# A change to a kernel

A Trainium2 kernel in raw Bass. Each change is traced through the code before it is run; then its result is given, and at the end why.

## The inputs

From the reference program:

~~~python
D_MODEL = 1024
BATCH = 1
SEQ = 256
DEPTH = 2
N_A_LAYERS = max(1, DEPTH // 2)
N_B_LAYERS = DEPTH - N_A_LAYERS
DIFF_HEADS = 8
DIFF_QK_DIM = 64
DIFF_V_DIM = 2 * DIFF_QK_DIM
T5_BUCKETS = 32
T5_MAX_DISTANCE = 128
MLA_HEADS = 16
MLA_QK_NOPE = 128
MLA_QK_ROPE = 64
MLA_V_DIM = 128
MLA_Q_LORA = 512
MLA_KV_LORA = 256
ROPE_BASE = 10000.0
D_FF = 2816
CONV_WIDTH = 3
PLE_DIM = 256
Q_BLOCK = 128
RMS_EPS = 1e-6
NEG_INF = -1e30
POS_OFFSET_MAX = 1024
GRID_W = 64
CTX_LEN = 256
N_MIXERS = 2
HEAD_DIM = 64
NORM_EPS = 1e-6
ATTN_SCALE = HEAD_DIM ** -0.5
A_HEADS = 16
A_KV_HEADS = 4
A_GROUP = A_HEADS // A_KV_HEADS
A_WIDTH = A_HEADS * HEAD_DIM
A_KV_WIDTH = A_KV_HEADS * HEAD_DIM
A_IN = 2 * A_WIDTH + 2 * A_KV_WIDTH
ROPE_THETA = 10000.0
ROPE_AXIS_DIM = HEAD_DIM // 2
ROPE_HALF = ROPE_AXIS_DIM // 2
B_HEADS = 16
B_WIDTH = B_HEADS * HEAD_DIM
B_IN = 4 * B_WIDTH
WIN_R = 8
WIN_C = 16
N_A_LAYERS_2 = (DEPTH + N_MIXERS - 1) // N_MIXERS
N_B_LAYERS_2 = DEPTH // N_MIXERS
def setup_inputs(seed=0):
    out = dict(first_inputs(seed))
    for name, value in second_inputs(seed + 1).items():
        if name != "x":
            out[name + "_2"] = value
    return out
def setup_inputs(seed=0):
    import zlib
    import numpy as np
    out = dict(_drawn_inputs(seed))
    spreads = {}
    factors = {'a_lam_k1': 8.0,
     'a_lam_q2': 8.0,
     'kv_norm': 4.726,
     'ckv_norm': 4.801,
     'k_nope_norm': 8.0,
     'k_pe_norm': 8.0,
     'b_cq_norm': 8.0,
     'b_q_nope_norm': 8.0,
     'b_q_pe_norm': 8.0,
     'ffn_conv_b': 3.682,
     'ple_norm': 6.194,
     'ctx_2': 4.431,
     'norm_g_2': 8.0,
     'b_mod_2': 8.0,
     'a_q_norm_g_2': 8.0,
     'a_k_norm_g_2': 8.0,
     'b_rpb_2': 64.0,
     'final_norm_g_2': 7.911}
    for name, (base, spread) in spreads.items():
        noise = np.random.default_rng([zlib.crc32(name.encode()), seed]).standard_normal(out[name].shape)
        drawn = base * np.exp(spread * noise) if base else spread * noise
        out[name] = __import__('jax').numpy.asarray(drawn.astype(out[name].dtype))
    for name, factor in factors.items():
        out[name] = (out[name] * factor).astype(out[name].dtype)
    return out
~~~

## The kernel

This version passes the check below. Parts that the changes do not touch are left out, as marked.

~~~python
import math
from contextlib import ExitStack
import numpy as np
import concourse.bass as bass
from concourse import mybir
F32 = mybir.dt.float32
F32R = mybir.dt.float32r
BF16 = mybir.dt.bfloat16
I32 = mybir.dt.int32
ACT = mybir.ActivationFunctionType
ALU = mybir.AluOpType
AX = mybir.AxisListType.X
# ... lines 13 to 16 left out
FF = 2816
FT = FF // P
# ... lines 19 to 26 left out
PLAIN = 16
CHUNKS = 8
GROUPS = 4
# ... lines 30 to 36 left out
START = {}
# ... lines 38 to 109 left out
def program(nc, x_tok, wst, wmod, vec, cst, x_t, ctx_t, p_t, pos, pos4, tab, rpb, lam4, grow, y_t):
    with ExitStack() as ctx:
        def sb(name, shape, dt=F32):
            return ctx.enter_context(nc.sbuf_tensor(name, shape, dt))
        def sem(name):
            return ctx.enter_context(nc.semaphore(name))
# ... lines 116 to 128 left out
        HSQ = sb("HSQ", [P, 2, 512])
        HRS = sb("HRS", [P, 2, 512])
# ... lines 131 to 134 left out
        HH = sb("HH", [P, 2, T], F32R)
        HL = sb("HL", [P, 2, T], F32R)
# ... lines 137 to 173 left out
        UB = ATT[:, :, :, :].rearrange("p a b c -> p (a b c)")
        U = [UB[:, 0:516].rearrange("p (a t) -> p a t", a=2), UB[:, 516:1032].rearrange("p (a t) -> p a t", a=2)]
        CB = [UB[:, 1032:1544].rearrange("p (a t) -> p a t", a=2), HSQ[:, 0, :].rearrange("p (a t) -> p a t", a=2)]
        SG = [HRS[:, 0, 0:T], HRS[:, 1, 0:T]]
        HID = [HRS[:, 0, T:2 * T], HRS[:, 1, T:2 * T]]
# ... lines 179 to 209 left out
        PRB = [ATP[:, :, :], RSQ[:, :, :], HSQ[:, :, :]]
# ... lines 211 to 226 left out
        def token_sum(b, n):
            return SM[:, 56 + 8 * (b % 2):56 + 8 * (b % 2) + n]
        def token_scale(b, n):
            return SM[:, 16 + 8 * (b % 2):16 + 8 * (b % 2) + n]
        def flat2(ap, i):
            return ap[:, 2 * i:2 * i + 2, :].rearrange("p n t -> p (n t)")
        def bc(ap, n):
            return ap.unsqueeze(1).broadcast_to([P, n, ap.shape[1]])
        G = [ctx.enter_context(nc.psum_tensor(f"G{i}", [P, 512], F32)) for i in range(2)]
        AA = ctx.enter_context(nc.psum_tensor("A", [P, 2048], F32))
        RO = ctx.enter_context(nc.psum_tensor("R", [P, 1024], F32))
        A = [AA[:, 512 * i:512 * i + 512] for i in range(4)]
        R, O = RO[:, 0:512], RO[:, 512:1024]
        ST = [R, O]
        w_raw = [sem(f"w_raw{i}") for i in range(RAWS)]
        w_hi, w_lo, w_used = sem("w_hi"), sem("w_lo"), sem("w_used")
        bank_free = [sem("bank_free0"), sem("bank_free1")]
        in_vec, in_cst, in_x, in_cx, in_tab, in_p, in_nb, in_lam = (
            sem("in_vec"), sem("in_cst"), sem("in_x"), sem("in_cx"), sem("in_tab"), sem("in_p"), sem("in_nb"),
            sem("in_lam"))
        x_hi, x_lo, x_full = sem("x_hi"), sem("x_lo"), sem("x_full")
        h_upd = sem("h_upd")
        tm_mm, tm_sq, tm_ss, tm_rt, tm_rc, tm_ap, tm_tr, tm_ev, tm_xl, tm_v, in_row = (
            sem("tm_mm"), sem("tm_sq"), sem("tm_ss"), sem("tm_rt"), sem("tm_rc"), sem("tm_ap"), sem("tm_tr"),
            sem("tm_ev"), sem("tm_xl"), sem("tm_v"), sem("in_row"))
        row_sq, row_mm, row_rt, row_ok = sem("row_sq"), sem("row_mm"), sem("row_rt"), sem("row_ok")
        row_tr, row_col = sem("row_tr"), sem("row_col")
        hn_sq, hn_ss, hn_rt, hn_rc, hn_ok, hn_tr = (sem("hn_sq"), sem("hn_ss"), sem("hn_rt"), sem("hn_rc"),
                                                    sem("hn_ok"), sem("hn_tr"))
        rp_mm, rp_a, rp_b, rp_ok = sem("rp_mm"), sem("rp_a"), sem("rp_b"), sem("rp_ok")
        at_s, at_b, at_mx, at_ex, at_rc, at_lm, at_pa, at_p, at_t, at_tc, at_pv, at_g, at_oh, at_o = (
            sem("at_s"), sem("at_b"), sem("at_mx"), sem("at_ex"), sem("at_rc"), sem("at_lm"), sem("at_pa"), sem("at_p"),
            sem("at_t"), sem("at_tc"), sem("at_pv"), sem("at_g"), sem("at_oh"), sem("at_o"))
# ... lines 260 to 266 stand in the diff
                                                      sem("t_near"), sem("t_far"))
        r_dve, r_sin = sem("r_dve"), sem("r_sin")
        l_dve, l_exp, l_ok = sem("l_dve"), sem("l_exp"), sem("l_ok")
        m_zero, m_sil, m_used, m_y, m_tr, m_ok = (sem("m_zero"), sem("m_sil"), sem("m_used"), sem("m_y"), sem("m_tr"),
                                                  sem("m_ok"))
        m_raw = [sem(f"m_raw{i}") for i in range(RMS)]
        sum_step = sem("sum_step")
        r_raw = [sem(f"r_raw{i}") for i in range(2)]
        r_vec = [sem(f"r_vec{i}") for i in range(2)]
        h_sq = sem("h_sq")
        mask_ok = sem("mask_ok")
        z_ok = sem("z_ok")
        fin_sq, out_g, out_p = sem("fin_sq"), sem("out_g"), sem("out_p")
        nb_ok, small_ok, out_t, y_out = sem("nb_ok"), sem("small_ok"), sem("out_t"), sem("y_out")
        ao_x = sem("ao_x")
        in_gain = sem("in_gain")
        in_x2, in_xt, x_sq = sem("in_x2"), sem("in_xt"), sem("x_sq")
        XS = {}
        n = 0
        for name, m in (("l0", 8), ("l0_o", 8), ("ffn0", 8), ("pg0", 8), ("l1", 16),
                        ("ffn1", 8), ("pg1", 8), ("ac", 8), ("a", 8), ("b", 8), ("bc", 8)):
            n += m
            XS[name] = n
        RSW = {}
        n = 0
        SUMMED = {"ffn0": RSQ, "pg0": RSQ, "l1": RSQ, "ac": ATP, "ffn1": RSQ, "pg1": RSQ, "a": RSQ}
        for name, k in (("l0", 0), ("ffn0", 1), ("pg0", 2), ("l1", 3), ("ac", 5), ("ffn1", 4), ("pg1", 6),
                        ("a", 7), ("b", 8), ("bc", 9), ("fin", 10)):
            m = 0 if k == 0 else 1 if name in SUMMED else 4
            RSW[name] = (n, m, k)
            n += m
        SQP = {"pg0": [RSQ[:, 0, :], RSQ[:, 1, :], HSQ[:, 1, :], RSQ[:, 1, :]]}
        for name in ("l1", "pg1", "a"):
# ... lines 300 to 311 left out
        def _(sp):
            def panel(p, slot, freed):
                if freed is not None:
                    sp.wait_ge(w_lo, freed)
# ... lines 316 to 330 left out
            with sp.Fori(1, turns) as i:
# ... lines 332 to 341 left out
        def _(pe):
# ... lines 343 to 356 left out
            def x_come(fresh, k, kt, per=1):
                if isinstance(fresh, list):
# ... lines 359 to 363 left out
            def gemm_unit(u, p, first, kt, x, ncol, width=T, xh=XH, xl=XL, fresh=None, per=1, out=None):
# ... lines 365 to 367 left out
                for c in range(ncol):
                    for k in range(kt):
# ... lines 370 to 375 left out
                        at = x[k] if isinstance(x, list) else x + k
# ... lines 377 to 382 left out
                        if i % PT == PT - 1:
                            m.then_inc(w_used, 1)
# ... lines 385 to 423 left out
            def token_unit(u, x, width, per, fresh=None, midway=None):
# ... lines 425 to 432 left out
                for k in range(kt):
# ... lines 434 to 443 left out
                    if k % per == per - 1 or k == kt - 1:
                        m.then_inc(w_used, 1)
# ... lines 446 to 484 left out
            def head_unit(tag, order, width, ready):
                kt = max(k for _, k in order) + 1
                done = 0
                for n, (c, k) in enumerate(order):
# ... lines 489 to 502 left out
                    if now > done:
                        m.then_inc(w_used, now - done)
# ... lines 505 to 509 left out
            def attention(s, scores, value, filler=0, behind=None, meanwhile=(0, 0), first=0, last=None, ready=()):
                units = attn_units(s)
                width = 1 if s == "l0" else 2
                for n in range(first, len(units) + 3 if last is None else last):
# ... lines 514 to 522 left out
                    def turn():
                        if 2 <= n <= len(units) + 1:
                            nk = units[n - 2][2]
                            a = AU0[s] + n - 2
                            for u, copied in ready:
                                if n - 2 == u:
                                    pe.wait_ge(tm_v, copied)
                            pe.wait_ge(at_p, a + 1)
                            if a >= 1:
                                pe.wait_ge(at_tc, a)
                            for c in range(width):
                                for k in range(nk):
                                    m = nc.tensor.transpose(ST[c][:, k * P:(k + 1) * P],
                                                            PRB[a % 3][:, c, k * P:(k + 1) * P], IDT)
                            m.then_inc(at_t, 1)
                    def values():
                        if n >= 3 and units[n - 3][4]:
                            p, qt, nk, job, last = units[n - 3]
# ... lines 541 to 545 left out
                    if s == "a":
                        turn()
                        values()
                    else:
                        values()
                        turn()
# ... lines 552 to 572 left out
            def first_unit(u, at4):
# ... lines 574 to 577 left out
                for k in range(KD):
# ... lines 579 to 588 left out
                    if k % 2:
                        m.then_inc(w_used, 1)
# ... lines 591 to 629 left out
                    m.then_inc(hn_tr, 1)
            pe.wait_ge(tm_ev, 8)
            pe.wait_ge(tm_v, 4)
            fill(12)
            pe.wait_ge(bias_ok, 1)
            attention("l0", scores_l0, value_l0, 5)
            fill(14)
            heads_turn(0)
            fill(6)
            heads_turn(1)
            fill(6)
            for u in range(4):
                gemm_unit(U0["l0_o"] + u, START["l0_o"] + 2 * u, 0, KD, 8, 2,
                          fresh=[XS["l0_o"] - 4] * 4 + [XS["l0_o"]] * 4 if u == 0 else None)
            turn_modulators(A[0], 1)
            def ffn(layer):
                tag = f"ffn{layer}"
                p0, u0 = START[tag], U0[tag]
                hb = FT * layer
                def hidden(par, pslot, bslot, free, p):
                    pe.wait_ge(bank_free[bslot], free)
                    for c in range(2):
                        take(p + c)
                        for k in range(KD):
                            wh, wl = wtile((pslot + c) % SPL, k)
                            m = mm3(G[bslot][:, c * T:(c + 1) * T], wh, wl, XH[:, k, :], XL[:, k, :],
                                    k == 0, k == KD - 1)
                        m.then_inc(w_used, 1)
                def down(par, pslot, ready, p, first, last):
                    take(p)
                    pe.wait_ge(f_h, ready)
                    for c in range(KD):
# ... lines 662 to 667 stand in the diff
                    for c in range(2):
                        take(p0 + c)
                        for k in ks:
                            x_come(XS[tag], k, KD)
                            wh, wl = wtile((p0 + c) % SPL, k)
                            m = mm3((A[3] if c else G[u0 % 2])[:, 0:T], wh, wl, XH[:, k, :], XL[:, k, :], k == 0, k == KD - 1)
                        if k == KD - 1:
                            m.then_inc(w_used, 1)
                row_stats(tag)
                hidden(1, p0 + 2, (u0 + 1) % 2, (u0 + 1) // 2, p0 + 2)
                def tile(j, i=0):
                    q = p0 + 4 + 3 * (j - 2)
                    hidden(j % 2, q, (u0 + j) % 2, i * 2 + (u0 + j) // 2, i * 12 + q)
                    down(j % 2, q + 2, i * 4 + (hb + j - 1), i * 12 + (q + 2), j == 2, False)
                if layer == 0:
                    pe.wait_ge(m_ok, 1)
                v0 = CHUNKS // 2 * layer
                def modulated(buf, turn, start=False, stop=False):
                    pe.wait_ge(r_vec[buf], turn + (v0 + 1))
                    pe.wait_ge(r_raw[buf], turn * 16 + 16 * (v0 + 1))
                    modulate(SV[:, buf, :], buf, start, stop)
                for j in range(2, 7):
                    tile(j)
                modulated(0, 0, start=True)
                with pe.Fori(0, 3) as i:
                    tile(7, i)
                    tile(8, i)
                    modulated(1, i)
                    tile(9, i)
                    tile(10, i)
                    modulated(0, i + 1)
                tile(19)
# ... lines 700 to 702 left out
                down(0, p0 + 64, hb + FT - 1, p0 + 64, False, False)
                down(1, p0 + 65, hb + FT, p0 + 65, False, True)
# ... lines 705 to 741 left out
            for u, (name, g, kt, panels) in enumerate(TOKEN):
                if u == len(TOKEN) - 1:
# ... lines 744 to 746 left out
                    attention("l1", scores_l1, value_l1, last=2)
# ... lines 748 to 779 left out
            def gemm_wide(tag, n, fresh=None, u0=0):
                for u in range(u0, n):
# ... lines 782 to 797 left out
            def wide_unit(u, fresh, at4, at6):
                name, g, end = WIDE[u]
                for k in range(KD):
# ... lines 801 to 810 left out
                    if k % 2:
                        m.then_inc(w_used, 1)
# ... lines 813 to 856 left out
            for u in gemm_wide("a_z", 8):
# ... lines 858 to 861 left out
                elif u == 6:
                    pe.wait_ge(tm_ev, TBLOCKS + 12)
                    pe.wait_ge(rp_ok, RP["a_k"] + 2)
                    attention("a", scores_a, value_a, last=2)
            first_o = head_unit("a_o", [(0, k) for k in range(KD)], 2 * T, lambda k: pe.wait_ge(at_o, 2 * k + 2))
            attention("a", scores_a, value_a, first=2, last=4)
# ... lines 868 to 884 left out
            for u in range(5, 8):
                part_o(u, bank(U0["a_o"] + u)[:, T:512], 8).then_inc(w_used, 1)
# ... lines 887 to 896 left out
            def value_unit(g, midway=None):
                for k in range(KD):
# ... lines 899 to 907 left out
                    if k % 2:
                        m.then_inc(w_used, 1)
# ... lines 910 to 925 left out
            def first_scores():
                pe.wait_ge(tm_v, TVALS + 8)
                attention("b", scores_b, value_b, last=2)
# ... lines 929 to 938 left out
            for c in range(2):
# ... lines 940 to 944 left out
                m.then_inc(w_used, 1)
# ... lines 946 to 949 left out
        def _(dv):
# ... lines 951 to 957 left out
            def split_lo(p, slot, raw):
                dv.wait_ge(w_hi, p + 1)
                v.tensor_tensor(WL[:, slot, :], RAW[:, raw, :], WH[:, slot, :].bitcast(F32),
                                ALU.subtract).then_inc(w_lo, 1)
            def ahead(p):
                while nxt[0] < min(p + SPL, NPAN):
                    split_lo(nxt[0], nxt[0] % SPL, nxt[0] % RAWS)
                    nxt[0] += 1
            def used(p):
                dv.wait_ge(w_used, p)
# ... lines 968 to 973 left out
            def x_rest(src, gain, xb, n, k0=0):
                for k in range(k0, n):
                    xn[0] += 1
                    dv.wait_ge(x_hi, xn[0])
                    at = xb[k] if isinstance(xb, list) else xb + k
                    v.scalar_tensor_tensor(XL[:, at, :], src[:, k, :], col(gain, k),
                                           XH[:, at, :].bitcast(F32), ALU.mult, ALU.subtract).then_inc(x_lo, 1)
            def two(u):
                return G[u % 2][:, :].rearrange("p (a t) -> p a t", a=2)
            def evac(u, end, dst, buf):
                used(end)
                v.tensor_tensor(dst, two(u), bc(RST[:, buf, :], 2), ALU.mult).then_inc(bank_free[u % 2], 1)
            def evac_plain(u, end, dst):
                used(end)
# ... lines 988 to 994 left out
            def scaled(s, n):
# ... lines 996 to 1002 left out
                if s == "l0":
                    p0, p1 = PRB[a % 3][:, 0, 0:nk * P], PRB[a % 3][:, 1, 0:nk * P]
                    v.tensor_scalar(p1, p1, rc[:, 1:2], LAM, ALU.mult, ALU.mult).then_inc(at_lm, 1)
                    dv.wait_ge(at_lm, a + 1)
                    v.scalar_tensor_tensor(p0, p0, rc[:, 0:1], p1, ALU.mult, ALU.add).then_inc(at_p, 1)
# ... lines 1008 to 1012 left out
            def attention(s, bias, take_out=None, first=0, last=None, done=0):
                units = attn_units(s)
                for n in range(first, len(units) + 4 if last is None else last):
# ... lines 1016 to 1047 left out
            link(v.tensor_tensor(TD, TAB3, PREV3, ALU.subtract))
            for i in range(3):
# ... lines 1050 to 1052 left out
                if i < 2:
                    link(v.tensor_tensor(TREST, TD, THI, ALU.subtract))
# ... lines 1055 to 1150 left out
            link(v.tensor_tensor(SM[:, 3:4], SM[:, 7:8], SM[:, 6:7], ALU.subtract))
            link(v.tensor_scalar(LAM, SM[:, 3:4], -LAM_INIT, None, ALU.add))
            link(v.tensor_scalar(SUBG, col("sub"), 1.0 - LAM_INIT, None, ALU.mult))
            v.memset(SM[:, 33:34], 0.0).then_inc(bias_ok, 1)
# ... lines 1155 to 1171 left out
            def heads_rest(g):
                for tt in range(2):
# ... lines 1174 to 1176 left out
                    v.scalar_tensor_tensor(XL[:, 8 + 4 * g:12 + 4 * g, t], A[2 * g + tt].rearrange("p (k t) -> p k t", k=4), SUBG,
                                           XH[:, 8 + 4 * g:12 + 4 * g, t].bitcast(F32), ALU.mult,
                                           ALU.subtract).then_inc(x_lo, 2)
# ... lines 1180 to 1204 left out
            def add_out(tag, per, gain, late):
                for u in range(4):
# ... lines 1207 to 1213 left out
                    used(e)
# ... lines 1215 to 1226 left out
            def modulated_rest(layer, r, ks):
                for k in ks:
                    xn[0] += 1
                    dv.wait_ge(x_hi, xn[0])
                    v.scalar_tensor_tensor(XL[:, 8 * r + k, :], XT[r][:, k, :], MD[:, layer, r, k:k + 1],
                                           XH[:, 8 * r + k, :].bitcast(F32), ALU.add, ALU.subtract).then_inc(x_lo, 1)
            def modulated(layer, r, src, ks):
                modulated_full(layer, r, src, ks)
                modulated_rest(layer, r, ks)
            def ffn(layer):
                tag = f"ffn{layer}"
                p0, u0, hb = START[tag], U0[tag], FT * layer
                for b in range(2):
                    v.memset(U[b][:, :, 0:2], 0.0).then_inc(f_zero, 1)
                dv.wait_ge(f_zero, 2 * layer + 2)
                def tile(b, bslot, j, p, n):
                    dv.wait_ge(w_used, p)
                    if isinstance(j, int) and j == 0:
                        v.tensor_tensor(U[b][:, 0, 2:2 + T], G[bslot][:, 0:T], RST[:, 0, :], ALU.mult)
                        v.tensor_tensor(U[b][:, 1, 2:2 + T], A[3][:, 0:T], RST[:, 0, :], ALU.mult).then_inc(bank_free[bslot], 1)
                        return
                    v.tensor_tensor(U[b][:, :, 2:2 + T], G[bslot][:, :].rearrange("p (a t) -> p a t", a=2),
                                    bc(RST[:, 0, :], 2), ALU.mult).then_inc(bank_free[bslot], 1)
                def conv(b, j, n):
                    dv.wait_ge(f_c, 2 * n + 2)
                    for a in range(2):
                        w1 = V[:, bass.ds(j + VC[f"cw1_{layer}"] + FT * a, 1)]
                        v.scalar_tensor_tensor(CB[b][:, a, :], U[b][:, a, 1:1 + T], w1, CB[b][:, a, :], ALU.mult,
                                               ALU.add).then_inc(f_s1, 1)
                    for a in (1, 0):
                        dv.wait_ge(f_s1, 2 * n + a + 1)
                        w0 = V[:, bass.ds(j + VC[f"cw0_{layer}"] + FT * a, 1)]
                        v.scalar_tensor_tensor(CB[b][:, a, :], U[b][:, a, 0:T], w0, CB[b][:, a, :], ALU.mult,
                                               ALU.add).then_inc(f_g if a else f_a, 1)
                row_factor(tag, 0)
                ahead(p0 + 2)
                for j in range(2):
# ... lines 1264 to 1274 stand in the diff
                    turn(j % 2, (u0 + j) % 2, j, p, p + 3, p + 3, hb + j)
                    if j == 5:
                        dv.wait_ge(p_hi, layer + 1)
                        v.tensor_tensor(XL[:, 8:10, :], PIN[:, layer, :, :], XH[:, 8:10, :].bitcast(F32),
                                        ALU.subtract).then_inc(p_lo, 1)
                    if layer == 1 and j == 2:
# ... lines 1281 to 1294 stand in the diff
                a, b = f"pp{layer}", f"pg{layer}"
                ahead(START[b] - 2)
                x_rest(H, f"ple{layer}", GATE[layer], KD)
                ahead(START[b] + 1)
                def added(u):
                    dv.wait_ge(p_sg, 4 * layer + u + 1)
                    evacuated(dv, U0[a] + u)
                    v.tensor_tensor(PG[:, u % 2, :], PG[:, u % 2, :], flat2(PJ, u), ALU.mult).then_inc(p_m, 1)
                    dv.wait_ge(p_m, 4 * layer + u + 1)
                    v.tensor_tensor(flat2(H, u), flat2(H, u), PG[:, u % 2, :], ALU.add).then_inc(h_upd, 1)
                def tiles(u):
                    if layer == 0:
                        x_rest(H, "attn1", 0, 2 * u + 2, 2 * u)
                    else:
                        modulated_rest(0, 1, range(2 * u, 2 * u + 2))
                for u in range(4):
                    e = START[b] + 2 * u + 2
                    if u == 0:
                        row_factor(b, 0)
                    if u >= 2:
                        dv.wait_ge(h_upd, 8 * layer + 4 + u - 1)
                    evac(U0[b] + u, e, PG[:, u % 2, :].rearrange("p (a t) -> p a t", a=2), 0)
                    if u:
                        tiles(u - 1)
                    added(u)
                    ahead(e)
                    if u < 3:
                        ahead(e + 1)
                tiles(3)
                if layer == 0:
                    ahead(e + 1)
            ffn(0)
            ple(0)
            x_rest(H, "kvn", 8, 4)
            ahead(START["l1_dq"] + 3)
            x_rest(H, "kvn", 8, KD, 4)
            def token_rest(u):
                at, n = (0, 4) if u == 0 else (4, 2)
                for tt in range(2):
                    b = TBLK[u] + tt
                    dv.wait_ge(tm_ev, b + 1)
                    v.tensor_tensor(XL[:, at:at + n, tt * P:(tt + 1) * P],
                                    A[2 + tt][:, 0:n * P].rearrange("p (k t) -> p k t", k=n),
                                    XH[:, at:at + n, tt * P:(tt + 1) * P].bitcast(F32), ALU.subtract).then_inc(tm_xl, 1)
            for u, (name, g, kt, panels) in enumerate(TOKEN):
                outs = [G[0][:, :], G[1][:, :]] if u % 2 else A[0:2]
                if u == 0:
                    ahead(START["l1_dq"] + 3)
                    dv.wait_ge(row_rt, RSW["l1"][2] + 1)
                    v.reciprocal(RCOL[:, :], RCOL[:, :]).then_inc(row_ok, 1)
                    dv.wait_ge(row_ok, RSW["l1"][2] + 1)
                    dv.wait_ge(in_row, 16)
                elif u == 1:
                    ahead(TEND[0] + 1)
                    token_rest(0)
                ahead(TEND[u] - 1)
                if u == len(TOKEN) - 1:
                    attention("l1", no_bias, None, 0, 2)
                    scaled("l1", 2)
                if name == "ukv":
                    if u < len(TOKEN) - 1:
# ... lines 1356 to 1396 left out
            def out_l1(un, o, j):
                dv.wait_ge(at_oh, un[0] + 1)
                v.tensor_tensor(flat2(XL, un[0]), o[:, :], flat2(XH, un[0]).bitcast(F32), ALU.subtract).then_inc(at_g, 1)
# ... lines 1400 to 1474 left out
            for u in range(5):
                e = START["a_o"] + u + 1
                ahead(e)
                used(e)
# ... lines 1479 to 1481 left out
            def late_c(u):
                used(START["a_o"] + u + 1)
# ... lines 1484 to 1499 left out
            for u in range(4):
                e = START["b_q"] + 2 * u + 2
                ahead(e)
                used(e)
# ... lines 1504 to 1529 left out
            for u in range(4):
                e = START["b_o"] + 2 * u + 2
                ahead(e)
                if u < 3:
                    used(e)
                g = G[(U0["b_o"] + u) % 2]
                for c in range(2):
                    t = 2 * u + c
                    if u == 3:
                        used(e - 1 + c)
# ... lines 1540 to 1547 left out
        def _(ac):
            act = nc.scalar.activation
            nxt = [0]
            def split_hi(p, slot, raw, landed):
                ac.wait_ge(w_raw[raw], landed)
                if not isinstance(p, int) or p >= SPL:
                    ac.wait_ge(w_used, p - SPL + 1)
                act(WH[:, slot, :], RAW[:, raw, :], ACT.Copy).then_inc(w_hi, 1)
            def ahead(p):
                while nxt[0] < min(p + SPL, NPAN):
                    n = nxt[0]
                    split_hi(n, n % SPL, n % RAWS, 16 * (n // RAWS + 1))
                    nxt[0] += 1
# ... lines 1561 to 1563 left out
            def x_high(src, gain, xb, n, ready, free=None, k0=0):
                if free is not None:
                    ac.wait_ge(w_used, free)
                for k in range(k0, n):
                    ready(k)
                    act(XH[:, xb[k] if isinstance(xb, list) else xb + k, :], src[:, k, :], ACT.Copy, scale=col(gain, k)).then_inc(x_hi, 1)
# ... lines 1570 to 1573 left out
            def attention(s, out=None, first=0, last=None):
                units = attn_units(s)
                width = 1 if s == "l0" else 2
                for n in range(first, len(units) + 4 if last is None else last):
                    if 2 <= n <= len(units) + 1:
                        p, qt, nk, job, last = units[n - 2]
# ... lines 1580 to 1649 left out
            for u, (name, g, end) in enumerate(FIRST):
# ... lines 1651 to 1663 left out
                for tt in range(2):
# ... lines 1665 to 1667 left out
                    else:
                        ac.wait_ge(w_used, end)
# ... lines 1670 to 1706 left out
                for u in range(4):
                    e = START[tag] + per * (u + 1)
                    ahead(e - 1)
                    if late and u == 3:
                        x_high(H, gain, 0, 6, after(tag), e - 1)
                    elif u and not late:
                        x_high(H, gain, 0, 2 * u, after(tag), None, 2 * u - 2)
                    ahead(e)
                x_high(H, gain, 0, KD, after(tag), e if late else None, 6)
            splits("l0_o", 2, "ffn0", False)
            def ffn(layer):
                tag = f"ffn{layer}"
                p0, u0, hb = START[tag], U0[tag], FT * layer
                ahead(p0 + 1)
                root(tag, 0, D)
                if layer == 1:
                    root("ac", 1, D, R[:, T:2 * T])
                ahead(p0 + 2)
                def conv(b, bslot, freed, j, n):
                    ac.wait_ge(bank_free[bslot], freed)
                    if not isinstance(n, int) or n >= 2:
                        ac.wait_ge(f_h, n - 1)
                    for a in range(2):
                        act(CB[b][:, a, :], U[b][:, a, 2:2 + T], ACT.Identity,
                            bias=V[:, bass.ds(j + VC[f"cb_{layer}"] + FT * a, 1)],
                            scale=V[:, bass.ds(j + VC[f"cw2_{layer}"] + FT * a, 1)]).then_inc(f_c, 1)
                def gate(b, n):
                    ac.wait_ge(f_g, n + 1)
                    act(SG[b], CB[b][:, 1, :], ACT.Silu).then_inc(f_sg, 1)
                ahead(p0 + 3)
                conv(0, u0 % 2, u0 // 2 + 1, 0, hb)
                gate(0, hb)
# ... lines 1739 to 1750 stand in the diff
                    p = p0 + 4 + 3 * (j - 2)
                    turn(j % 2, (u0 + j) % 2, (u0 + j) // 2 + 1, j, p, p + 3, lands(p), hb + j)
# ... lines 1753 to 1763 stand in the diff
                a, b = f"pp{layer}", f"pg{layer}"
                def projected(u):
                    g = U0[a] + u
                    ac.wait_ge(w_used, START[a] + u // 2 + 1)
                    act(flat2(PJ, u), G[g % 2][:, :] if u < 2 else A[u - 2], ACT.Copy).then_inc(bank_free[g % 2], 1)
                after_gate = "a" if layer else "l1"
                def squared(i, name=b):
                    if name == after_gate:
                        ac.wait_ge(h_upd, 8 * layer + 5 + i)
                        if i == 0:
                            ac.wait_ge(row_mm, RSW[name][0])
                    if i == 3:
                        ac.wait_ge(sum_step, SUM0[name] + 1)
                    act(SQP[name][i], flat2(H, i), ACT.Square).then_inc(h_sq, 1)
                s = START[b]
                ahead(s - 2)
                x_high(H, f"ple{layer}", GATE[layer], 6, updated(8 * layer))
                projected(0)
                x_high(H, f"ple{layer}", GATE[layer], KD, updated(8 * layer), None, 6)
                projected(1)
                ahead(s - 1)
                squared(0)
                squared(1)
                ahead(s)
                squared(2)
                squared(3)
                projected(2)
                projected(3)
                ac.wait_ge(m_used, PLAIN + CHUNKS * (layer + 1))
                act(YS, O, ACT.Copy).then_inc(m_y, 1)
                load_table(ACT.Sqrt)
                ahead(s + 1)
                root(b, 0, D)
                load_table(ACT.Sigmoid)
                for u in range(4):
                    e = s + 2 * u + 2
                    evacuated(ac, U0[b] + u)
                    act(PG[:, u % 2, :], PG[:, u % 2, :], ACT.Sigmoid).then_inc(p_sg, 1)
                    ahead(e)
                    if u < 3:
                        ahead(e + 1)
                    elif layer == 1:
                        squared(u, after_gate)
                    if layer == 0:
                        x_high(H, "attn1", 0, 2 * u + 2, updated(4), None, 2 * u)
                    else:
                        modulated(0, 1, 0, range(2 * u, 2 * u + 2))
                    if u < 3 or layer == 0:
                        squared(u, after_gate)
                if layer == 0:
                    ahead(e + 1)
                load_table(ACT.Sqrt)
            def modulated(layer, r, n, ks):
                for k in ks:
                    ac.wait_ge(x_full, n + k + 1)
                    act(XH[:, 8 * r + k, :], XT[r][:, k, :], ACT.Identity, bias=MD[:, layer, r, k:k + 1]).then_inc(x_hi, 1)
            ffn(0)
            ple(0)
            x_high(H, "kvn", 8, 4, always, START["l1_dq"])
            ahead(START["l1_dq"] + 3)
            x_high(H, "kvn", 8, KD, always, None, 4)
            def token_out(u):
                name, g, kt, panels = TOKEN[u]
                for tt in range(2):
                    ac.wait_ge(tm_tr, TBLK[u] + tt + 1)
                    src = A[2 + tt].rearrange("p (k t) -> p k t", k=4)
                    t = slice(tt * P, (tt + 1) * P)
                    if name == "dq":
                        i = act(XH[:, 0:4, t], src, ACT.Copy)
                    elif name == "ckv":
                        act(KP[:, t], src[:, 2, :], ACT.Copy, scale=col("kpe"))
                        i = act(XH[:, 4:6, t], src[:, 0:2, :], ACT.Copy)
                    elif name == "uqp":
                        i = act(QP[:, 4 * g:4 * g + 4, t], src, ACT.Copy, scale=QG["l1p"])
# ... lines 1838 to 1855 left out
            for u, (name, g, kt, panels) in enumerate(TOKEN):
# ... lines 1857 to 1870 left out
                for tt in range(2):
                    if tt == 0:
                        ac.wait_ge(tm_mm, len(FIRST) + u + 1)
                    else:
                        ac.wait_ge(w_used, TEND[u])
# ... lines 1876 to 1922 left out
            for u, (name, g, end) in enumerate(WIDE):
# ... lines 1924 to 1928 left out
                def squared(tt):
# ... lines 1930 to 1932 left out
                    else:
                        ac.wait_ge(w_used, end)
# ... lines 1935 to 1952 left out
            for u in range(7):
                e = START["a_z"] + u + 1
                ahead(e)
                ac.wait_ge(w_used, e)
# ... lines 1957 to 1973 left out
            for u in range(4):
                e = START["b_z"] + 2 * u + 2
                ahead(e)
                ac.wait_ge(w_used, e)
# ... lines 1978 to 1980 left out
            for g in range(2):
# ... lines 1982 to 1985 left out
                for tt in (2, 3, 0, 1) if g else range(4):
                    if tt < 3:
                        ac.wait_ge(tm_mm, len(FIRST) + len(TOKEN) + 9 + 3 * g + tt + 1)
                    else:
                        ac.wait_ge(w_used, e)
# ... lines 1991 to 2012 left out
        def _(gp):
# ... lines 2014 to 2052 left out
                def ready(i):
                    gp.wait_ge(h_upd, base + per * (i + 1))
                return ready
            def always(i):
                pass
            gp.wait_ge(t_tab, 1)
            for c in range(1, 4):
                for j in range(16):
                    n = 16 * c + j
                    st = g.tensor_scalar(STEP[c][:, j * T:(j + 1) * T], POSF, TKEY[:, n:n + 1], None, ALU.is_ge)
                st.then_inc(t_more, 1)
            def gated(s, place):
                for n in range(AT_JOBS[s]):
                    j = AJ0[s] + n
                    m = j - AJ0["a"]
                    xh, xl = place(n)
                    gp.wait_ge(at_g, j + 1)
                    g.tensor_copy(xh, TMP[m % 2]).then_inc(at_oh, 1)
                    gp.wait_ge(at_oh, AT_JOBS["l1"] + m + 1)
                    g.tensor_tensor(xl, TMP[m % 2], xh.bitcast(F32), ALU.subtract).then_inc(at_o, 1)
            def rope(r, dst, cos):
                gp.wait_ge(rp_mm, r + 1)
                g.tensor_tensor(dst, dst, cos, ALU.mult).then_inc(rp_b, 1)
                gp.wait_ge(rp_b, r + 1)
                gp.wait_ge(rp_a, r + 1)
                g.tensor_tensor(dst, dst, ATP[:, r % 2, 0:T], ALU.add).then_inc(rp_ok, 1)
            def ffn(layer):
                hb, p0 = FT * layer, START[f"ffn{layer}"]
                def hidden(b, n, free):
                    if free is not None:
                        gp.wait_ge(w_used, free)
                    gp.wait_ge(f_sg, n + 1)
                    gp.wait_ge(f_a, n + 1)
                    g.tensor_tensor(HID[b], CB[b][:, 0, :], SG[b], ALU.mult).then_inc(f_hid, 1)
                    g.tensor_tensor(HH[:, b, :], CB[b][:, 0, :], SG[b], ALU.mult).then_inc(f_hh, 1)
                    gp.wait_ge(f_hid, n + 1)
                    gp.wait_ge(f_hh, n + 1)
                    g.tensor_tensor(HL[:, b, :], HID[b], HH[:, b, :].bitcast(F32), ALU.subtract).then_inc(f_h, 1)
                hidden(0, hb, None)
                hidden(1, hb + 1, None)
                gathers(layer, 0, 0)
                gathers(layer, 1, 0)
                for j in range(2, 6):
                    hidden(j % 2, hb + j, p0 + 3 * j + 1)
                with gp.Fori(0, GROUPS - 1) as i:
                    for d in range(4):
# ... lines 2099 to 2105 stand in the diff
                    if i >= RMS:
                        gp.wait_ge(m_used, i - RMS + 1)
                    gp.dma_start(RN[:, i % RMS, :], wmod[i // 2].rearrange("p (h c) -> (p h) c", h=2)[P * (i % 2):P * (i % 2) + P, :]).then_inc(m_raw[i % RMS], 16)
            def gathers(layer, k, i):
                first, used = CHUNKS * (layer + 1), PLAIN + CHUNKS * layer
                if k < 2:
                    gp.wait_ge(m_used, used)
                else:
                    gp.wait_ge(m_used, i * 2 + (used + k - 1))
                vectors = SC[:, k, :] if k < 2 else SC[:, bass.ds(i * 2 + k, 1), :].rearrange("p a c -> p (a c)")
                g.tensor_copy(SV[:, k % 2, :], vectors).then_inc(r_vec[k % 2], 1)
                src = wmod[first + k] if k < 2 else wmod[bass.ds(i * 2 + (first + k), 1)].rearrange("a p c -> p (a c)")
                gp.dma_start(RM[:, k % 2, :, :].rearrange("p g c -> p (g c)"), src).then_inc(r_raw[k % 2], 16)
            gp.dma_start(PIN, p_t).then_inc(in_p, 16)
            gp.dma_start(GROW, grow.broadcast_to([P, 768])).then_inc(in_row, 16)
            gp.wait_ge(t_mm, 1)
            panels(0, 2)
            gp.wait_ge(t_mm, 2)
            panels(2, 4)
            gp.wait_ge(bias_ok, 1)
            def head_squares(h):
                gp.wait_ge(at_g, h + 1)
                if h == 4:
                    gp.wait_ge(hn_ss, 1)
                o = OTOK[:, :, h * P:(h + 1) * P]
                g.tensor_tensor(HRS[:, :, (h % 4) * P:(h % 4 + 1) * P], o, o, ALU.mult).then_inc(hn_sq, 1)
            nextp = 4
            for h in range(8):
                upto = min(PLAIN, 6 + (10 * h + 35) // 8)
                panels(nextp, upto)
                nextp = upto
                head_squares(h)
# ... lines 2138 to 2181 left out
def _ffn_tiles(w_in, w_out):
    a = _tiles(w_in[:, :FF]).reshape(FT, KD, P, P)
    g = _tiles(w_in[:, FF:]).reshape(FT, KD, P, P)
    o = w_out.reshape(FT, P, KD, P).transpose(0, 2, 1, 3)
    out = [a[0], g[0], a[1], g[1]]
    for j in range(2, FT):
        out += [a[j], g[j], o[j - 2]]
    return np.concatenate(out + [o[FT - 2], o[FT - 1]])
# ... lines 2190 to 2311 left out
~~~

## The check

Each version is built for the chip and then run in the instruction-level simulator with its race detector on. The run must end, and the outputs must be finite and agree with the reference within bounds. A version can fail by a data race, a semaphore race, a deadlock, NaN or inf, wrong values, a read of memory that it has not written, or a refusal by the build. The simulator fills memory that was never written with NaN and refuses most reads of bytes that still belong to an earlier tile.

## Change 1, to the kernel above

~~~diff
--- before.py
+++ after.py
@@ -260,7 +260,7 @@
         q_gain = sem("q_gain")
         f_c, f_s1, f_g, f_a, f_sg, f_hid, f_hh, f_h = (sem("f_c"), sem("f_s1"), sem("f_g"), sem("f_a"), sem("f_sg"),
                                                        sem("f_hid"), sem("f_hh"), sem("f_h"))
-        f_zero, bias_ok = sem("f_zero"), sem("bias_ok")
+        f_zero, bias_ok, f_dn = sem("f_zero"), sem("bias_ok"), sem("f_dn")
         p_hi, p_lo, p_sg, p_m = sem("p_hi"), sem("p_lo"), sem("p_sg"), sem("p_m")
         v_ok, cq_ok, x_norm, dve_step = sem("v_ok"), sem("cq_ok"), sem("x_norm"), sem("dve_step")
         t_tab, t_step, t_more, t_mm, t_near, t_far = (sem("t_tab"), sem("t_step"), sem("t_more"), sem("t_mm"),
@@ -662,6 +662,8 @@
                         wh, wl = wtile(pslot % SPL, c)
                         m = mm3(A[c // 2][:, (c % 2) * T:(c % 2 + 1) * T], wh, wl, HH[:, par, :], HL[:, par, :],
                                 first and c % 2 == 0, last)
+                        if last and c in (1, 3, 5):
+                            m.then_inc(f_dn, 1)
                     m.then_inc(w_used, 1)
                 pe.wait_ge(bank_free[u0 % 2], u0 // 2)
                 for ks in (range(6), range(6, KD)):
@@ -1264,11 +1266,26 @@
                     tile(j, (u0 + j) % 2, j, p0 + 2 * j + 2, hb + j)
                     ahead(p0 + 3 + j)
                     conv(j, j, hb + j)
-                def turn(b, bslot, j, p, s, r, n):
+                def last_hidden(b, n):
+                    dv.wait_ge(w_used, p0 + 3 * FT - 2)
+                    dv.wait_ge(f_sg, n + 1)
+                    dv.wait_ge(f_a, n + 1)
+                    v.tensor_tensor(HID[b], CB[b][:, 0, :], SG[b], ALU.mult).then_inc(f_hid, 1)
+                    v.tensor_tensor(HH[:, b, :], CB[b][:, 0, :], SG[b], ALU.mult).then_inc(f_hh, 1)
+                    dv.wait_ge(f_h, n)
+                    dv.wait_ge(f_hid, n + 1)
+                    dv.wait_ge(f_hh, n + 1)
+                    v.tensor_tensor(HL[:, b, :], HID[b], HH[:, b, :].bitcast(F32), ALU.subtract).then_inc(f_h, 1)
+                def turn(b, bslot, j, p, s, r, n, last=False):
                     split_lo(p + 3, s % SPL, (r + 0) % RAWS)
                     tile(b, bslot, j, p + 2, n)
+                    if last:
+                        conv(b, j, n)
                     split_lo(p + 4, (s + 1) % SPL, (r + 1) % RAWS)
-                    conv(b, j, n)
+                    if last:
+                        last_hidden(b, n)
+                    else:
+                        conv(b, j, n)
                     split_lo(p + 5, (s + 2) % SPL, (r + 2) % RAWS)
                 for j in range(2, 6):
                     p = p0 + 4 + 3 * (j - 2)
@@ -1281,14 +1298,21 @@
                         row_factor("ac", 1)
                     elif layer == 1 and j < 5:
                         modulated_full(0, 1, CX, range(4 * j - 12, 4 * j - 8))
-                with dv.Fori(0, GROUPS) as i:
+                def trip(i):
                     for d in range(4):
                         p = p0 + 16 + 3 * d
-                        turn(d % 2, (u0 + d) % 2, i * 4 + (6 + d), i * 12 + p, p + 3, p + 3, i * 4 + (hb + 6 + d))
+                        turn(d % 2, (u0 + d) % 2, i * 4 + (6 + d), i * 12 + p, p + 3, p + 3, i * 4 + (hb + 6 + d),
+                             isinstance(i, int) and d == 3)
+                with dv.Fori(0, GROUPS - 1) as i:
+                    trip(i)
+                trip(GROUPS - 1)
                 nxt[0] = p0 + 67
                 ahead(p0 + 65)
                 for b in range(4):
-                    used(p0 + 66)
+                    if b < 3:
+                        dv.wait_ge(f_dn, 3 * layer + b + 1)
+                    else:
+                        used(p0 + 66)
                     v.tensor_tensor(H[:, 2 * b:2 * b + 2, :], H[:, 2 * b:2 * b + 2, :],
                                     A[b][:, :].rearrange("p (a t) -> p a t", a=2), ALU.add).then_inc(h_upd, 1)
             def ple(layer):
@@ -1739,12 +1763,18 @@
                 ahead(p0 + 4)
                 conv(1, (u0 + 1) % 2, (u0 + 1) // 2 + 1, 1, hb + 1)
                 gate(1, hb + 1)
-                def turn(b, bslot, freed, j, p, s, lands, n):
+                def turn(b, bslot, freed, j, p, s, lands, n, last=False):
                     split_hi(p + 3, s % SPL, s % RAWS, lands[0])
+                    if last:
+                        conv(b, bslot, freed, j, n)
                     split_hi(p + 4, (s + 1) % SPL, (s + 1) % RAWS, lands[1])
-                    conv(b, bslot, freed, j, n)
+                    if last:
+                        gate(b, n)
+                    else:
+                        conv(b, bslot, freed, j, n)
                     split_hi(p + 5, (s + 2) % SPL, (s + 2) % RAWS, lands[2])
-                    gate(b, n)
+                    if not last:
+                        gate(b, n)
                 def lands(p):
                     return [16 * ((p + 3 + d) // RAWS + 1) for d in range(3)]
                 for j in range(2, 6):
@@ -1753,11 +1783,14 @@
                     if j == 4:
                         ac.wait_ge(in_p, 16)
                         act(XH[:, 8:10, :], PIN[:, layer, :, :], ACT.Copy).then_inc(p_hi, 1)
-                with ac.Fori(0, GROUPS) as i:
+                def trip(i):
                     for d in range(4):
                         p = p0 + 16 + 3 * d
                         turn(d % 2, (u0 + d) % 2, i * 2 + ((u0 + 6 + d) // 2 + 1), i * 4 + (6 + d), i * 12 + p, p + 3,
-                             [i * 32 + x for x in lands(p)], i * 4 + (hb + 6 + d))
+                             [i * 32 + x for x in lands(p)], i * 4 + (hb + 6 + d), isinstance(i, int) and d == 3)
+                with ac.Fori(0, GROUPS - 1) as i:
+                    trip(i)
+                trip(GROUPS - 1)
                 nxt[0] = p0 + 67
                 ahead(p0 + 65)
             def ple(layer):
@@ -2099,7 +2132,7 @@
                         hidden(d % 2, i * 4 + (hb + 6 + d), i * 12 + (p0 + 3 * d + 19))
                         if d % 2:
                             gathers(layer, 2 + d // 2, i)
-                for j in range(18, FT):
+                for j in range(18, FT - 1):
                     hidden(j % 2, hb + j, p0 + 3 * j + 1)
             def panels(first, end):
                 for i in range(first, end):
~~~

### Trace

1. The diff, hunk by hunk.
- Semaphores: `f_dn` is added.
- PE `down`: with `last`, the matmuls of c = 1, 3, 5 raise `f_dn`. Banks A[0..2] are touched.
- DVE `last_hidden`: it writes HID[b], HH[:, b], HL[:, b] and raises `f_hid`, `f_hh`, `f_h`. `turn` with `last` runs conv one split earlier and `last_hidden` in its place.
- DVE `trip`: Fori covers three groups and the fourth is Python code. The H additions for b < 3 wait on `f_dn` instead of `w_used`.
- ACT `turn`: with `last`, conv and gate each move one split earlier.
- ACT `trip`: the same peeling.
- GpSimd: the tail loop `range(18, FT - 1)` drops j = 21.

2. Peeling. FT = 22 and GROUPS = 4. DVE and ACT loops cover j = 6..17, and `trip(3)` covers j = 18, 19, 20, 21. `isinstance(i, int) and d == 3` selects d = 3, so j = 3*4 + 9 = 21, b = 1, n = hb + 21. For d = 3, p = p0 + 25 + 36 = p0 + 61. In `tile` the special branch needs j == 0, so an integer j of 18..21 does not take it. The integer p in `split_hi` still takes the wait `w_used, p - SPL + 1`. GpSimd runs j = 0, 1, 2..5, 6..17 and 18..20. Each j is computed once, so the counts agree.

3. Can the reordering deadlock? In layer 0, `ahead(p0 + 4)` followed by a first turn splitting p0 + 7 gives SPL = 3. ACT in turn 21: `split_hi(p0+64)` waits w_used p0+62. Then conv waits `bank_free` from DVE's tile 21, which itself follows `split_lo(p0+64)` and w_used p0+63. `split_hi(p0+65)` waits w_used p0+63, gate waits `f_g`, and `split_hi(p0+66)` waits w_used p0+64. DVE conv needs `f_c` 2n+2 from ACT's conv, which stands ahead of `split_hi(p0+65)`. PE reaches w_used p0+64 with the down of panel p0+63, which needs f_h = hb+20 and that panel's splits, made in turn 20. No cycle is seen.

4. Operands of `last_hidden`. All are SBUF tiles on the Vector engine with the shapes GpSimd used, HH as F32R. Is HH[:, 1] still being read? Panels of tile j are q = p0 + 4 + 3(j-2), with the down at q + 2. Tile 21 has its down at p0 + 63, which reads parity 1, the hidden of j = 19. `dv.wait_ge(w_used, p0 + 3 * FT - 2)` is p0 + 64, so that down is complete. HID[1] last belonged to j = 19, and f_h ≥ hb+20 was required by that same down. The data in parity 1 is safe.

5. `f_dn`. The last down runs c = 0..7, two per bank, so the increments follow the completion of A[0], A[1] and A[2]. The Trainium skill's TensorE page says matmuls start and complete in program order, so an increment at c = 1 covers c = 0. The waits are 3*layer + 1, 2, 3, and each layer adds three. DVE reads A[b] while PE writes the next bank, so there is no shared bank. The remaining c = 7 raises `w_used` at p0 + 66, on which b = 3 waits. These counts hold.

6. Earlier `h_upd`. DVE may now begin the H additions while downs of c = 2..7 run. Those matmuls read HH, HL and weight slots. XH was last read by hidden 21, complete before w_used p0+63. Nothing collides in the printed lines.

7. The semaphores with two producers. In layer 0 (hb = 0), GpSimd's `hidden(0, 20, …)` raises `f_hid` from 20 to 21 and waits `gp.wait_ge(f_hid, n + 1)`, that is 21. It then reads HID[0] for HL[:, 0]. DVE's `last_hidden(1, 21)` raises `f_hid` too. Is that raise ordered after GpSimd's wait for 21?
The DVE waits ahead of it are three:
- w_used p0+64, which gives f_h ≥ 20, so hidden 0..19 are done.
- f_sg ≥ 22, from ACT's gate 21. ACT's conv 21 waits `f_h, n - 1` = 20, again only j = 19.
- f_a ≥ 22, raised by DVE's own conv 21.
None requires hidden 20. PE asks for f_h = 21 only in `down(0, p0 + 64, hb + FT - 1, …)`, which raises w_used to p0 + 65, one past what DVE awaits.

8. Could lines 700 to 702 on PE add the missing order? They are left out. PE's printed waits on GpSimd products are `f_h`, `r_vec` and `r_raw`. The gathers behind the latter two stand after hidden 17 at the latest, so they do not cover hidden 20. No printed line closes the question.

9. The line that looks like the guard is `dv.wait_ge(f_h, n)`, with n = 21. It does wait for hidden 20 in full, but it stands after the two raises of `f_hid` and `f_hh`. It makes the `f_h` increments well ordered (21 by GpSimd, then 22 by DVE). It does not hold back the other two.

10. Following it to the failure: with `f_hid` = 20, GpSimd issues its HID[0] multiply. DVE, if released by f_sg and f_a, finishes HID[1] first and makes `f_hid` 21. GpSimd's wait for 21 passes on the wrong engine's increment, and the HL[:, 0] subtraction may read HID[0] before it is complete. The same holds for `f_hh` and HH[:, 0]. The skill's GPSIMD page says a Pool instruction reading what another core wrote needs that wait. Here each core keeps its own partitions, but the wait is still one that either engine's increment can satisfy.

11. Next layer: are GpSimd's raises of `f_h` to 23 ordered after DVE's 22? The last down waits f_h = hb + 22, then `f_dn` leads to DVE's H updates and everything later. That holds.

12. Weighing. Peeling, deadlock, banks and `f_dn` close. What remains is the unordered pair of increments on `f_hid` and on `f_hh`, with a GpSimd wait at hb + 21 that either can meet. It exists in both layers and on any schedule as an absence of order. A data race on HID[0] is its consequence and would be met after it. The forecast is a semaphore race.

Verdict before the run: it fails with a semaphore race (chance of passing: 10 in 100).

### Result

The version failed with a semaphore race.

~~~text
SemaphoreRace: DVE (I-9736) increments semaphore 170:f_hid from 21 to 22 and is not ordered after Pool (I-14483)'s wait for it >= 21, which can be met by Pool (I-14480) (incremented it to 21) and also by this update: on hardware the wait may pass after either.
~~~

## Trying a fix

Steps 7 and 9 found it. DVE I-9736 is `last_hidden` raising 170:f_hid to 22; Pool I-14480 and I-14483 are hidden 20's raise to 21 and its wait. `f_hh` has the same slip. `dv.wait_ge(f_h, n)` must precede both raises.

~~~diff
--- before.py
+++ after.py
@@ -1269,9 +1269,9 @@
                 def last_hidden(b, n):
                     dv.wait_ge(w_used, p0 + 3 * FT - 2)
+                    dv.wait_ge(f_h, n)
                     dv.wait_ge(f_sg, n + 1)
                     dv.wait_ge(f_a, n + 1)
                     v.tensor_tensor(HID[b], CB[b][:, 0, :], SG[b], ALU.mult).then_inc(f_hid, 1)
                     v.tensor_tensor(HH[:, b, :], CB[b][:, 0, :], SG[b], ALU.mult).then_inc(f_hh, 1)
-                    dv.wait_ge(f_h, n)
                     dv.wait_ge(f_hid, n + 1)
                     dv.wait_ge(f_hh, n + 1)
~~~

With n = hb + 21, the moved wait ends only after hidden 20 raised `f_h`, which stands behind its waits on `f_hid` and `f_hh`. DVE's raises of all three then follow. Hidden 20 needs gate 20, conv 20 and w_used p0 + 61, all ahead of turn 21, so no cycle appears and no count changes. The remaining risk is a second fault in the earlier H additions, whose readers stand partly in left-out lines. Chance of passing: 85 in 100.

The patched version passed the check.

The run confirms that the moved wait orders DVE's raises after GpSimd's waits, without a deadlock; the patched version was not run on a chip. It cures the fault for `f_hid` and `f_hh`, in both layers. It gives up DVE's HID[1] and HH[:, 1] multiplies beside hidden 20. "must precede both raises" is too strong: a semaphore of DVE's own, with GpSimd's layer 1 counts one lower, is another place.

## Why change 1 failed

The rule comes from the message and the tools' source: an increment that a `>=` wait did not count, but that it could also be met by, must be ordered after that wait, or after the increments it counted. Before the change GpSimd alone raised `f_hid` and `f_hh`, so its program order gave that.

On a chip the wait could pass before GpSimd's own write of HID[0] completes. Whether the subtraction then reads stale bytes is unclear.

The trace in hindsight. The forecast was right, for the reported cause. Steps 7 and 9 decided it, and they hold. Step 7's three waits are those inside `last_hidden`; the earlier ones of turn 21, on `f_c`, `f_s1`, `w_hi` and `w_used` p0 + 63, do not require hidden 20 either. Step 8's list of PE's waits on GpSimd products is not complete, since PE also waits for `at_o` and `rp_ok` in the attention code. Step 8 left open what the left-out lines do; the result settles that they add no order. The stale read in step 10 was neither shown nor excluded. Step 12's data race on HID[0] was not reported; the patched version removes the early release it rested on. The `f_hh` twin was likely, and the patched version lacks it too.

To carry over. When part of a loop's work moves to another engine, check each semaphore that both engines then raise: the new raise must be ordered after every old wait that it could satisfy and that does not count it, or after the raises that the wait counts. Where nothing gives that order yet, a guarding wait before the raise can give it, or the new engine can have a semaphore of its own, with later counts shifted.
